# A change to a kernel

A Trainium2 kernel in raw Bass. Each change is traced through the code before it is run; then its result is given, and at the end why.

## The inputs

From the reference program:

~~~python
D_MODEL = 1024
BATCH = 1
SEQ = 256
DEPTH = 1
CHUNK = 64
P_DIM = 256
SB_HEAD_DIM = 64
SB_WIDTH = 3 * D_MODEL // 8
SB_HEADS = SB_WIDTH // SB_HEAD_DIM
SB_QBLOCK = 128
ML_HEADS = 4
ML_WIDTH = 3 * D_MODEL // 8
ML_HEAD_DIM = ML_WIDTH // ML_HEADS
CONV_K = 4
SGU_WIDTH = D_MODEL - SB_WIDTH - ML_WIDTH
SGU_GROUPS = 4
SGU_GROUP_DIM = SGU_WIDTH // SGU_GROUPS
SGU_BLOCK = 128
IN_SPLITS = (SB_WIDTH, SB_WIDTH, SB_WIDTH, ML_WIDTH, ML_WIDTH, ML_WIDTH, ML_WIDTH, ML_HEADS, ML_HEADS, SGU_WIDTH, SGU_WIDTH)
N_IN = 3 * SB_WIDTH + 4 * ML_WIDTH + 2 * ML_HEADS + 2 * SGU_WIDTH
N_GROUPS = 4
EXPERTS_PER_GROUP = 8
N_EXPERTS = N_GROUPS * EXPERTS_PER_GROUP
TOP_K = 2
D_EXPERT = D_MODEL // 4
MOE_BLOCK = 512
EPS = 1e-6
F32 = jnp.float32
CONV_WIDTH = D_MODEL
CONV_TAPS = 31
DIFF_HEADS = 8
DIFF_HEAD_DIM = 64
DIFF_V_DIM = 2 * DIFF_HEAD_DIM
QK_WIDTH = DIFF_HEADS * 2 * DIFF_HEAD_DIM
ATTN_WIDTH = DIFF_HEADS * DIFF_V_DIM
ROPE_THETA = 500000.0
Q_BLOCK = 128
TOP_K_2 = 8
def setup_inputs(seed=0):
    out = dict(first_inputs(seed))
    for name, value in second_inputs(seed + 1).items():
        if name != "x":
            out[name + "_2"] = value
    return out
def setup_inputs(seed=0):
    import zlib
    import numpy as np
    out = dict(_drawn_inputs(seed))
    spreads = {}
    factors = {'conv_b': 3.664,
     'igate_b': 46.644,
     'sgu_ln_b': 3.869,
     'router_gb': 3.415,
     'router_eb': 2.961,
     'ple_norm_g': 2.904,
     'norm1_g_2': 2.667,
     'conv_dw_b_2': 4.176,
     'conv_ln_g_2': 3.118,
     'conv_ln_b_2': 7.364,
     'b_pw2_2': 5.397,
     'q_norm_g_2': 4.268,
     'k_norm_g_2': 5.502,
     'lambda_q1_2': 124.96,
     'lambda_k1_2': 124.312,
     'lambda_q2_2': 7.469,
     'lambda_k2_2': 4.346,
     'subln_g_2': 2.757}
    for name, (base, spread) in spreads.items():
        noise = np.random.default_rng([zlib.crc32(name.encode()), seed]).standard_normal(out[name].shape)
        drawn = base * np.exp(spread * noise) if base else spread * noise
        out[name] = __import__('jax').numpy.asarray(drawn.astype(out[name].dtype))
    for name, factor in factors.items():
        out[name] = (out[name] * factor).astype(out[name].dtype)
    return out
~~~

## The kernel

This version passes the check below. Parts that the changes do not touch are left out, as marked.

~~~python
import contextlib
import math
import numpy as np
import concourse.bass as bass
from concourse import mybir
F32 = mybir.dt.float32
I32 = mybir.dt.int32
BF16 = mybir.dt.bfloat16
F32R = mybir.dt.float32r
ALU = mybir.AluOpType
ACT = mybir.ActivationFunctionType
AX = mybir.AxisListType
P = 128
T = 256
TT = T // P
D = 1024
KC = D // P
EPS = 1e-6
RING = 6
SLOT = KC * 512
SBW, SBH, SBD = 384, 6, 64
MLW, MLH, MLD = 384, 4, 96
SGW, SGG, SGD = 256, 4, 64
CONV_K = 4
TAPS = 31
AH, AD = 8, 64
# ... lines 27 to 56 left out
    before = eng.value_load(m.lst[0:1, 2 * m.N - 1:2 * m.N], min_val=0, max_val=MAX_EXTRA * m.N)
# ... lines 58 to 61 left out
def moe_sp(sp, m, ev, start=True):
# ... lines 63 to 99 left out
def moe_act(act, m, ev, ps):
# ... lines 101 to 106 left out
    def one(g, r):
# ... lines 108 to 114 left out
        act.activation(m.ys[:, 0:512], ps[:, BD, :], ACT.Copy, scale=m.sc[:, 1:2]).then_inc(ev(m.p + "ya"), 1)
# ... lines 116 to 154 left out
        dve.tensor_scalar(m.S, m.iota[:, T:2 * T], m.sc[:, 0:1], None, ALU.is_equal).then_inc(ev(m.p + "S"), 1)
# ... lines 156 to 245 left out
def route_lists_dve(dve, m, ev, ps):
# ... lines 247 to 255 left out
    dve.tensor_copy(m.count, b[:, 2 * E:3 * E])
    dve.drain()
    dve.tensor_scalar(m.pos, m.pos, -1.0, None, ALU.add)
    c = m.count.rearrange("p (n h) -> p n h", h=2)
# ... lines 260 to 286 left out
def build_program(nc, A, out):
    ctx = contextlib.ExitStack()
    with ctx:
        def sb(name, shape, dt=F32):
            return ctx.enter_context(nc.sbuf_tensor(name, shape, dt))
        sems = {}
        def ev(name):
            if name not in sems:
                sems[name] = nc.alloc_semaphore(name=name)
            return sems[name]
        def renew():
            old = [name for name in sems if not name.startswith("w_in")]
            nc.clear_and_free_semaphores([sems.pop(name) for name in old])
        BIG, FAR = 1e30, 3e38
        loose = dict(allow_small_or_imprecise_dtypes=True)
        ring = sb("ring", [P, RING, SLOT])
        x_tm = sb("x_tm", [P, TT, D])
        hn_tm = sb("hn_tm", [P, TT, D])
        hT = sb("hT", [P, KC, T])
        ident = sb("ident", [P, P])
        ntri = sb("ntri", [P, P])
        nones = sb("nones", [P, P])
        sel4 = sb("sel4", [MLH, MLH, P])
        selq = sb("selq", [P, P])
        rows = sb("rows", [N_ROWS, P])
        cols = sb("cols", [P, N_ROWS])
        rows96 = sb("rows96", [40, MLD])
        cols96 = sb("cols96", [MLD, 40])
        gate_w = sb("gate_w", [P, KC, 2 * MLH])
        gate_b = sb("gate_b", [MLH, 2])
        stat = sb("stat", [P, 64])
        eps_c = sb("eps_c", [P, 1])
        EPSC = eps_c[:, 0:1]
        parts = sb("parts", [P, TT, D], F32R)
        slot_tok = sb("slot_tok", [P, T], F32R)
        mod = nc.dram_tensor("mod", [1, 6 * D], F32, kind="Internal").ap()
# ... lines 323 to 328 stand in the diff
        tri = sb("tri", [P, P])
        lst = sb("lst", [1, 320], I32)
        ps = ctx.enter_context(nc.psum_tensor("ps", [P, 8, 512], F32))
        WORK = 16032
        work = sb("work", [P, WORK])
        def carver(at=0):
            at = [at]
            def take(name, shape):
                n = 1
                for d in shape[1:]:
                    n *= d
                v = work[0:shape[0], at[0]:at[0] + n]
                at[0] += n
                assert at[0] <= WORK, (name, at[0])
                if len(shape) == 3:
                    v = v.rearrange("p (a b) -> p a b", a=shape[1])
                if len(shape) == 4:
                    v = v.rearrange("p (a b c) -> p a b c", a=shape[1], b=shape[2])
                return v
            return take
        mb = carver()
        qaT = mb("qaT", [P, 3, T])
        kaT = mb("kaT", [P, 3, T])
        va = mb("va", [P, TT, SBW])
        convbuf = mb("convbuf", [P, 2 * MLH * (T + CONV_K - 1)])
        cT = convbuf[0:MLD].rearrange("p (j t) -> p j t", j=2 * MLH)
        qkT = mb("qkT", [MLD, 2 * MLH, T])
        vba = mb("vba", [P, TT, MLH, MLD + 1])
        ob = mb("ob", [P, TT, MLW])
        uv = mb("uv", [P, TT, 2, SGW])
# ... lines 359 to 361 left out
        scratch = mb("scratch", [P, TT, D])
# ... lines 363 to 371 left out
        def moe_buffers(prefix, E):
# ... lines 373 to 381 left out
            m.count = take("count", [P, E])
# ... lines 383 to 385 left out
            m.tok3 = take("tok3", [P, 3 * TT, D // 2]).bitcast(BF16)
# ... lines 387 to 393 left out
            m.ys = take("ys", [P, D])
# ... lines 395 to 398 left out
            m.view_d = lambda slot: slot_view(slot, 4, D)
# ... lines 400 to 404 left out
        bc1 = m1.take("bc1", [P, D])
# ... lines 406 to 414 left out
        pg = m1.take("pg", [P, TT, D])
# ... lines 416 to 419 left out
        def load_d(w):
            def load(eng, slot, h, e, sem):
                eng.dma_start(slot_view(slot, 4, D)[:, 2 * h:2 * h + 2, :],
# ... lines 423 to 431 left out
        v_tm = mc("v_tm", [P, TT, D])
        gc = mc("gc", [P, TT, D])
# ... lines 434 to 437 left out
        qg = mc("qg", [P, 2, AD])
        subg = mc("subg", [P, 2 * AD])
        lqk = mc("lqk", [P, 4, AD])
        st2 = mc("st2", [P, 128])
        rot = mc("rot", [P, 2, TT, 8])
        lnm = mc("lnm", [P, T])
        qk_sq = qT.rearrange("p a b -> p (a b)").rearrange("p (t d) -> p t d", t=TT)
        gc_c = gc.rearrange("p t d -> p (t d)").rearrange("p (c t) -> p c t", c=KC)
        aT = mc("aT", [P, 3 * P])
        q_tm, k_tm, o_tm = kT.rearrange("p a b -> p (a b)").rearrange("p (t d) -> p t d", t=TT), hn_tm, hn_tm
        ga = uT.rearrange("p a b -> p (a b)")[:, 0:TT * D].rearrange("p (t d) -> p t d", t=TT)
# ... lines 449 to 452 left out
        bcs = qT.rearrange("p a b -> p (a b)")[:, 0:D]
        posi = sb("posi", [P, TT], I32)
        roti = sb("roti", [P, TT * 8], I32)
        invf = sb("invf", [P, 8])
        m2 = moe_buffers("b_", 64)
        m2.incs = (16, 16, 32)
        bc2 = m2.take("bc2", [P, 3, D])
# ... lines 460 to 495 left out
            for par in range(2):
                for r, x in enumerate(m.slots[par]):
                    slot_total[x] += m.incs[r] * m.N // 2
                    slot_user[x] = (m.p + "acc", 1)
            n_loads += 3 * m.N
        L_IN = [add_load(colblock(w_in, c * 384, 384), KC, 384, "proj", n)
                for c, n in enumerate((5, 8, 10, 14, 18, 20, 22))]
        L_IN.append(add_load(colblock(w_in, 2696, 512), KC, 512, "proj", 24))
        L_ADA = [add_load(colblock(A["w_ada_2"][0], n * 512, 512), KC, 512, "ada_part", n + 1) for n in range(12)]
        L_OUT = [add_load(colblock(A["w_out"][0], n * 512, 512), KC, 512, "o_proj", 2 * n + 2) for n in range(2)]
        N_MIX = len(loads)
        add_moe(m1)
        L_PLE = [add_load(colblock(A["ple_gate_w"][0], n * 512, 512), KC, 512, "ple_g", 2 * n + 2) for n in range(2)]
        L_PROJ = add_load(A["ple_proj_w"][0].rearrange("(k p) n -> p k n", p=P), 2, D, "ple_p", 4)
        w_in2 = A["w_in_2"][0]
        def cols2(c, by, value):
            return add_load(colblock(w_in2, 512 * c, 512), KC, 512, by, value)
        L_A = [cols2(c, "u_proj", v) for c, v in ((0, 8), (2, 8), (1, 16), (3, 16))]
        L_QKV = [cols2(4 + c, "qkv", 2 * c + 2) for c in range(6)]
        L_G = [cols2(10 + c, "gates2", 2 * c + 2) for c in range(4)]
        L_PW = [add_load(colblock(A["w_pw2_2"][0], n * 512, 512), KC, 512, "pw", 2 * n + 2) for n in range(2)]
        L_O2 = [add_load(colblock(A["w_out_2"][0], n * 512, 512), KC, 512, "o2", 2 * n + 2) for n in range(2)]
        L_SGU = add_load(colblock(A["w_sh_gu_2"][0], 0, 512), KC, 512, "sh_gu", 4)
        L_SD = add_load(A["w_sh_down_2"][0].rearrange("(k p) n -> p k n", p=P), 2, D, "sh_d", 1)
        add_moe(m2)
        NUM = (7, 3)
        def load(sp, i):
            x = loads[i]
            if x["free"]:
# ... lines 525 to 539 stand in the diff
                kw = {} if gain is None else dict(scale=cols[:, gain + c:gain + c + 1])
                act.activation(hT[:, c, :], ps[:, 4 + c // 2, (c % 2) * T:(c % 2 + 1) * T], ACT.Copy, **kw)
            act.drain().then_inc(ev(done), 1)
        def scale_rows(dve, name, gain=None, out=hn_tm):
            dve.wait_ge(ev(name), 1)
            for t in range(TT):
                if gain is None:
                    dve.tensor_scalar(out[:, t, :], x_tm[:, t, :], stat[:, 4 + t:5 + t], None, ALU.mult)
                else:
                    dve.scalar_tensor_tensor(out[:, t, :], x_tm[:, t, :], stat[:, 4 + t:5 + t], gain, ALU.mult,
                                             ALU.mult)
        def arrived(pe, i):
            pe.wait_ge(ev(f"w_in{loads[i]['slot']}"), loads[i]["here"])
        def transposes(pe, src, bank0, name):
            for c in range(KC):
                for t in range(TT):
                    last = pe.transpose(ps[:, bank0 + c // 2, (c % 2) * T + t * P:(c % 2) * T + (t + 1) * P],
                                        src[:, t, c * P:(c + 1) * P], ident[:])
                if c % 2:
                    last.then_inc(ev(name), 1)
        with nc.Block() as first:
            @first.sync
            def _(sp):
                xv = A["x"][0].rearrange("(t p) d -> p t d", p=P)
                for t in range(TT):
                    sp.dma_start(x_tm[:, t, :], xv[:, t, :]).then_inc(ev("x_in"), 16)
                def rowdma(dst, src):
                    sp.dma_start(dst, src).then_inc(ev("rows_in"), 16)
                rowdma(rows[R_N1:R_N1 + 8, :], A["norm1_g"][0].rearrange("(c p) -> c p", p=P))
# ... lines 569 to 574 left out
                rowdma(rows96[0:32, :], A["conv_w"][0].rearrange("k (j c) -> (k j) c", c=MLD))
                rowdma(rows96[32:40, :], A["conv_b"][0].rearrange("(j c) -> j c", c=MLD))
# ... lines 577 to 587 left out
                sp.dma_start(bc1, A["norm2_g"].to_broadcast([P, D])).then_inc(ev("n2_in"), 16)
# ... lines 589 to 594 left out
                sp.dma_start(bc1, A["final_g"].rearrange("(a d) -> a d", a=1).to_broadcast([P, D])).then_inc(ev("fg_in"), 16)
# ... lines 596 to 600 left out
            @first.gpsimd
            def _(pool):
                pool.memset(ident[:], 0.0)
                pool.memset(ntri[:], -1.0)
                pool.memset(nones[:], -1.0)
                pool.memset(sel4[:], 0.0)
                pool.memset(selq[:], 0.0)
                pool.memset(eps_c[:], EPS)
                pool.drain()
                pool.affine_select(out=ident[:], in_=ident[:], compare_op=ALU.not_equal, fill=1.0, base=0,
                                   pattern=[[-1, P]], channel_multiplier=1)
                pool.affine_select(out=ntri[:], in_=ntri[:], compare_op=ALU.is_ge, fill=0.0, base=0,
                                   pattern=[[-1, P]], channel_multiplier=1)
                pool.affine_select(out=sel4[:], in_=sel4[:], compare_op=ALU.not_equal, fill=1.0, base=0,
                                   pattern=[[-1, MLH], [0, P]], channel_multiplier=1)
                sq = selq[:].rearrange("p (a c) -> p a c", a=4)
                pool.affine_select(out=selq[:], in_=selq[:], compare_op=ALU.not_equal, fill=1.0, base=0,
                                   pattern=[[0, P]], channel_multiplier=1)
                for j in range(1, 4):
                    pool.drain()
                    pool.affine_select(out=selq[:], in_=selq[:], compare_op=ALU.not_equal, fill=1.0, base=-32 * j,
                                       pattern=[[0, P]], channel_multiplier=1)
                pool.memset(cT[:, :, 0:CONV_K - 1], 0.0)
                pool.memset(vba[:, :, :, MLD:MLD + 1], 1.0)
                pool.memset(ones[:], 1.0)
                pool.memset(zero[:], 0.0)
                pool.iota(iota[:, 0:T], pattern=[[1, T]], base=0, channel_multiplier=0, **loose)
                pool.iota(iota[:, T:], pattern=[[1, T]], base=-OFF, channel_multiplier=0, **loose)
                pool.iota(tok[:], pattern=[[P, TT]], base=-OFF, channel_multiplier=1, **loose)
# ... lines 630 to 636 stand in the diff
                                       pattern=[[0, 2], [1, P]], channel_multiplier=-1).then_inc(
                                           ev("sb_masked") if strict else ev("ml_masked"), 1)
                def mod_row(n):
                    pool.wait_ge(ev("ada_out"), n + 1)
                    pool.dma_start(mod[:, n * 512:(n + 1) * 512], modst[:]).then_inc(ev("mod_out"), 16)
                for h in range(SBH):
                    pool.wait_ge(ev("sb_softplus"), h + 1)
                    keep_causal(spb[:, h % 2, :], True)
                    mod_row(2 * h)
                    pool.wait_ge(ev("sb_weights"), h + 1)
# ... lines 647 to 666 stand in the diff
                act.drain().then_inc(ev("cols_ready"), 1)
                for c in range(KC):
                    act.wait_ge(ev("h_T"), c // 2 + 1)
                    act.activation(hT[:, c, :], ps[:, c // 2, (c % 2) * T:(c % 2 + 1) * T], ACT.Copy,
                                   scale=cols[:, R_N1 + c:R_N1 + c + 1])
                act.drain().then_inc(ev("hT_ready"), 1)
                act.activation(stat[:, 16:24], cols[:, R_C:R_C + 8], ACT.Exp, scale=-1.0).then_inc(ev("c_exp"), 1)
                g = 0
                def take(dst, view, func=ACT.Copy, **kw):
                    nonlocal g
                    act.wait_ge(ev("proj"), g + 1)
                    act.activation(dst, view(ps[:, g % 4, :]), func, **kw).then_inc(ev("proj_evac"), 1)
                    g += 1
                for j in range(2):
                    take(gT[:, j, :], lambda b: b[0:MLH, 0:T], ACT.Identity, bias=gate_b[:, j:j + 1])
                for c in range(3):
                    take(qaT[:, c, :], lambda b: b[:, 0:T], ACT.Copy, scale=SBD ** -0.5)
                for c in range(3):
                    take(kaT[:, c, :], lambda b: b[:, 0:T])
                for t in range(TT):
                    take(va[:, t, :], lambda b: b[:, 0:SBW])
                for j in range(2 * MLH):
                    take(cT[:, j, CONV_K - 1:], lambda b: b[0:MLD, 0:T])
                for t in range(TT):
                    take(vba[:, t, :, 0:MLD], lambda b: b[:, 0:MLW].rearrange("p (h d) -> p h d", h=MLH))
                for t in range(TT):
                    take(ob[:, t, :], lambda b: b[:, 0:MLW], ACT.Sigmoid)
                for t in range(TT):
                    take(uv[:, t, :, :].rearrange("p a c -> p (a c)"), lambda b: b[:, :], ACT.Gelu_apprx_tanh)
                act.drain().then_inc(ev("proj_all"), 1)
                def conv_silu():
# ... lines 698 to 700 left out
                    act.dma_start(lnb[:, 0, :], A["sgu_ln_g"].to_broadcast([P, SGW])).then_inc(ev("sgu_in"), 16)
                    act.dma_start(lnb[:, 1, :], A["sgu_ln_b"].to_broadcast([P, SGW])).then_inc(ev("sgu_in"), 16)
                def gate_ln():
                    act.activation(gT[:, 2, :], gT[:, 1, :], ACT.Abs)
                    act.drain()
                    act.activation(gT[:, 3, :], gT[:, 2, :], ACT.Exp, scale=-1.0)
                    act.drain()
                    act.activation(gT[:, 4, :], gT[:, 3, :], ACT.Ln, bias=1.0).then_inc(ev("f_ln"), 1)
                def ada(n):
                    act.wait_ge(ev("ada_part"), n + 1)
                    if n >= 1:
                        act.wait_ge(ev("ada_bc"), n)
                    act.copy(adap[:], ps[:, 2, :]).then_inc(ev("ada_row"), 1)
                for h in range(SBH):
                    zb = ps[:, 4 + h % 2, 0:3 * P]
                    act.wait_ge(ev("sb_z"), h + 1)
                    if h >= 2:
                        act.wait_ge(ev("sb_softplus"), h - 1)
                    act.activation(spt[:, h % 2, :], zb, ACT.Abs)
                    act.drain()
                    act.activation(spt[:, h % 2, :], spt[:, h % 2, :], ACT.Exp, scale=-1.0)
                    act.drain()
                    act.activation(spt[:, h % 2, :], spt[:, h % 2, :], ACT.Ln, bias=1.0).then_inc(ev("sb_ln"), 1)
                    ada(2 * h)
                    act.wait_ge(ev("sb_r"), h + 1)
                    if h >= 2:
                        act.wait_ge(ev("sb_y"), h - 1)
                    act.activation(amt[:, h % 2, :], zb, ACT.Exp).then_inc(ev("sb_weights"), 1)
                    ada(2 * h + 1)
                    if h == 1:
                        gate_ln()
                    if h == 2:
                        conv_silu()
                    if h == 4:
                        act.wait_ge(ev("g_scan"), 1)
                        act.activation(gT[:, 6, :], gT[:, 6, :], ACT.Exp).then_inc(ev("g_exp"), 1)
# ... lines 737 to 751 stand in the diff
                    bb = ps[:, 6, (h % 2) * T:(h % 2 + 1) * T]
# ... lines 753 to 761 stand in the diff
                                   scale=cols[:, R_YG + c:R_YG + c + 1])
                act.drain().then_inc(ev("yT_ready"), 1)
                norm(act, "h1_ready", "rstd2")
                chunks_out(act, "h2_T", "h2T_ready")
                part_out(act, m1, ev, 0)
                act.wait_ge(ev("g_shift"), 1)
                for t in range(TT):
                    act.activation(gr[:, t, :], gl[:, t, :], ACT.Exp, accum_out=stat[:, 16 + t:17 + t])
                act.drain().then_inc(ev("g_expd"), 1)
                part_out(act, m1, ev, 1)
                act.wait_ge(ev("e_shift"), 1)
                act.activation(er, er, ACT.Exp).then_inc(ev("e_expd"), 1)
                part_out(act, m1, ev, 2)
                moe_act(act, m1, ev, ps)
                norm(act, "h3_ready", "rstd3")
                chunks_out(act, "h3_T", "h3T_ready", R_PLE)
                act.wait_ge(ev("p_T"), 1)
                act.copy(pT.rearrange("p a b -> p (a b)"), ps[:, 0, :]).then_inc(ev("pT_ready"), 1)
                for n in range(2):
                    for t in range(TT):
                        act.wait_ge(ev("ple_g"), 2 * n + t + 1)
                        act.activation(pg[:, t, n * 512:(n + 1) * 512], ps[:, 4 + 2 * n + t, :], ACT.Sigmoid).then_inc(
                            ev("ple_sig"), 1)
                norm(act, "h4_ready", "rstd4")
            @first.vector
            def _(dve):
                dve.wait_ge(ev("rstd1"), 1)
                dve.memset(gT[:, 7, :], 1.0)
                for t in range(TT):
                    dve.tensor_scalar(hn_tm[:, t, :], x_tm[:, t, :], stat[:, 4 + t:5 + t], None,
                                      ALU.mult).then_inc(ev("hn1"), 1)
                dve.wait_ge(ev("c_exp"), 1)
                dve.tensor_scalar_add(stat[:, 16:24], stat[:, 16:24], 1.0)
                dve.drain()
                dve.reciprocal(stat[:, 16:24], stat[:, 16:24])
                dve.drain()
                dve.tensor_tensor(cact[:], cols[:, R_C:R_C + 8], stat[:, 16:24], ALU.mult)
# ... lines 799 to 849 left out
                mean = stat[:, 32:40].rearrange("p (t g) -> p t g", t=TT)
                var = stat[:, 24:32].rearrange("p (t g) -> p t g", t=TT)
                sq = hn_tm[:, 0, 0:TT * SGW].rearrange("p (t g c) -> p t g c", t=TT, g=SGG)
                full = [P, TT, SGG, SGD]
                dve.tensor_reduce(mean, v4, AX.X, ALU.add)
                dve.drain()
                dve.tensor_scalar(mean, mean, 1.0 / SGD, None, ALU.mult)
# ... lines 857 to 861 left out
                dve.tensor_reduce(var, sq, AX.X, ALU.add).then_inc(ev("sgu_var"), 1)
                dve.wait_ge(ev("sgu_rstd"), 1)
# ... lines 864 to 866 left out
                dve.tensor_tensor(v3, v3, lnb[:, 0:1, :].to_broadcast([P, TT, SGW]), ALU.mult)
                dve.drain()
                dve.tensor_tensor(v3, v3, lnb[:, 1:2, :].to_broadcast([P, TT, SGW]), ALU.add).then_inc(ev("sgu_v"), 1)
# ... lines 870 to 873 left out
                for h in range(MLH):
# ... lines 875 to 878 left out
                    dve.scalar_tensor_tensor(spb[:, h % 2, :], ps[:, 4 + h % 2, 0:3 * P], MLD ** -0.5,
# ... lines 880 to 887 left out
                yc = hn_tm[:, :, SBW + MLW:D]
# ... lines 889 to 894 left out
                sumsq(stat[:, 24:26], yc, hn_tm[:, :, 0:SGW], None).then_inc(ev("yc_ss"), 1)
                dve.wait_ge(ev("yc_rstd"), 1)
                for t in range(TT):
                    dve.tensor_scalar(yc[:, t, :], yc[:, t, :], stat[:, 24 + t:25 + t], None, ALU.mult)
                dve.drain()
                dve.wait_ge(ev("sb_y"), SBH)
                ya = hn_tm[:, :, 0:SBW]
                for t in range(TT):
                    dve.tensor_copy(ya[:, t, :], ps[:, t, 0:SBW])
                dve.drain()
                sumsq(stat[:, 24:26], ya, hn_tm[:, :, SBW:SBW + MLW], None).then_inc(ev("ya_ss"), 1)
                dve.wait_ge(ev("ya_rstd"), 1)
                for t in range(TT):
                    dve.tensor_scalar(ya[:, t, :], ya[:, t, :], stat[:, 24 + t:25 + t], None, ALU.mult)
                dve.drain().then_inc(ev("ya_done"), 1)
                dve.wait_ge(ev("ml_y"), MLH)
                hb = hn_tm[:, :, SBW:SBW + MLW].rearrange("p t (h d) -> p t h d", h=MLH)
                den = stat[:, 40:48].rearrange("p (t h) -> p t h", t=TT)
                num = [ps[:, NUM[t], 0:MLH * (MLD + 1)].rearrange("p (h d) -> p h d", h=MLH) for t in range(TT)]
                for t in range(TT):
                    dve.tensor_copy(den[:, t, :], num[t][:, :, MLD])
# ... lines 916 to 920 left out
                dve.reciprocal(stat[:, 40:48], stat[:, 40:48])
                dve.drain()
                for t in range(TT):
                    dve.tensor_tensor(hb[:, t], num[t][:, :, 0:MLD], den[:, t, :].unsqueeze(2).to_broadcast([P, MLH, MLD]),
                                      ALU.mult)
                dve.drain()
                for t in range(TT):
                    dve.tensor_tensor(scratch[:, t, 0:MLW], hn_tm[:, t, SBW:SBW + MLW], hn_tm[:, t, SBW:SBW + MLW], ALU.mult)
                dve.drain()
                for t in range(TT):
                    dve.tensor_reduce(stat[:, 24 + 4 * t:28 + 4 * t],
                                      scratch[:, t, 0:MLW].rearrange("p (h d) -> p h d", h=MLH), AX.X, ALU.add)
                dve.drain().then_inc(ev("yb_ss"), 1)
                dve.wait_ge(ev("yb_rstd"), 1)
                for t in range(TT):
                    dve.tensor_tensor(hb[:, t], hb[:, t],
                                      stat[:, 24 + 4 * t:28 + 4 * t].unsqueeze(2).to_broadcast([P, MLH, MLD]), ALU.mult)
                dve.drain()
                dve.tensor_tensor(hn_tm[:, :, SBW:SBW + MLW], hn_tm[:, :, SBW:SBW + MLW], ob, ALU.mult)
# ... lines 940 to 947 left out
                scale_rows(dve, "rstd2", bc1)
# ... lines 949 to 989 left out
                dve.tensor_reduce(stat[:, 18:20], m1.gate, AX.X, ALU.add)
                dve.drain()
                dve.tensor_tensor(stat[:, 18:20], stat[:, 18:20], stat[:, 16:18], ALU.mult)
                dve.drain()
                dve.reciprocal(stat[:, 18:20], stat[:, 18:20])
                dve.drain()
                for t in range(TT):
                    dve.tensor_scalar(m1.gate[:, t, :], m1.gate[:, t, :], stat[:, 18 + t:19 + t], None, ALU.mult)
# ... lines 998 to 1005 left out
                scale_rows(dve, "rstd3")
# ... lines 1007 to 1017 left out
                scale_rows(dve, "rstd4", bc1, x_tm)
                dve.drain().then_inc(ev("x1_ready"), 1)
            @first.tensor
            def _(pe):
# ... lines 1022 to 1024 left out
                pe.transpose(ps[0:MLD, 7, 64:104], rows96[:], ident[0:40, 0:40]).then_inc(ev("rows_T"), 1)
# ... lines 1026 to 1041 left out
                for i, (kind, m) in enumerate([("T", P), ("T", P), ("tok", 0), ("T", MLD), ("T", MLD), ("tok", 0), ("tok", 0),
# ... lines 1043 to 1048 left out
                    else:
                        n = w.shape[2]
# ... lines 1051 to 1136 left out
                for t in range(TT):
                    for gg in range(SGG):
                        c = t * SGW + gg * SGD
                        last = pe.matmul(ps[:, 2, c:c + SGD], sgwT[:, gg, :], uv[:, t, 1, gg * SGD:(gg + 1) * SGD],
                                         start=True, stop=True)
                last.then_inc(ev("sgu_mix"), 1)
                def ml_y(h):
                    a = spb[:, h % 2, :]
                    o = slice(h * (MLD + 1), (h + 1) * (MLD + 1))
# ... lines 1146 to 1206 left out
        with nc.Block() as second:
            @second.sync
            def _(sp):
                def small(dst, src, name="c2_in"):
                    sp.dma_start(dst, src).then_inc(ev(name), 16)
                def vec(v, n=D):
                    return v.to_broadcast([P, n])
                small(bcn[:, 0:D], vec(A["norm1_g_2"]), "n3_in")
                small(bcn[:, D:2 * D], vec(mod[:, D:2 * D]), "n3_in")
                small(bcs, vec(mod[:, 0:D]), "n3_in")
# ... lines 1217 to 1221 left out
                small(qg[:, 0, :], vec(A["q_norm_g_2"], AD))
                small(qg[:, 1, :], vec(A["k_norm_g_2"], AD))
                small(subg, vec(A["subln_g_2"], 2 * AD))
                for j, nm in enumerate(("lambda_q1_2", "lambda_k1_2", "lambda_q2_2", "lambda_k2_2")):
                    small(lqk[:, j, :], vec(A[nm], AD))
# ... lines 1227 to 1232 left out
                sp.wait_ge(ev("at_s"), AH)
                sp.dma_start(bcu[:, 0, :], vec(A["b_pw2_2"])).then_inc(ev("bcu_in"), 16)
                sp.dma_start(bcu[:, 1, :], vec(mod[:, 2 * D:3 * D])).then_inc(ev("bcu_in"), 16)
                for i in L_PW + L_O2 + [L_SGU, L_SD]:
                    load(sp, i)
                moe_sp(sp, m2, ev)
                sp.wait_ge(ev("h5_ready"), 1)
                small(bc2[:, 0, :], vec(A["norm2_g_2"]), "n4_in")
                small(bc2[:, 1, :], vec(mod[:, 4 * D:5 * D]), "n4_in")
                small(bc2[:, 2, :], vec(mod[:, 3 * D:4 * D]), "n4_in")
                small(rw2, A["w_router_2"][0].rearrange("(k p) n -> p k n", p=P), "rw2_in")
                small(rb2, vec(A["router_bias_2"], 64), "rw2_in")
                sp.wait_ge(ev("h6_ready"), 1)
                sp.dma_start(bc2[:, 0, :], vec(mod[:, 5 * D:6 * D])).then_inc(ev("g2_in"), 16)
                moe_sp(sp, m2, ev, False)
                for t in range(TT):
                    for n in range(2):
                        sp.wait_ge(ev("out_ready"), 2 * t + n + 1)
                        sp.dma_start(out[0].rearrange("(t p) d -> p t d", p=P)[:, t, n * 512:(n + 1) * 512],
                                     out_tm[:, t, n * 512:(n + 1) * 512]).then_inc(ev("stored"), 16)
                sp.wait_ge(ev("stored"), 64)
            @second.gpsimd
            def _(pool):
                pool.memset(uT[:, :, 0:UPAD], 0.0)
                pool.memset(cmask, 0.0)
                for j in range(ROT):
                    pool.memset(invf[:, j:j + 1], float(np.float32(THETA) ** np.float32(-j / ROT)))
                pool.drain()
                blk = cmask.rearrange("p (a c) -> p a c", a=3)[:, 0:3:2, :]
# ... lines 1262 to 1267 stand in the diff
            def _(act):
                norm(act, None, "rstd5")
                act.wait_ge(ev("dw_T"), 1)
                act.copy(dwc.rearrange("p c k -> p k c"), ps[:, 0, 0:248].rearrange("p (k c) -> p k c", c=KC))
                act.copy(cc, ps[:, 0, 256:280])
                act.drain().then_inc(ev("dw_ready"), 1)
                chunks_out(act, "h5_T", "h5T_ready")
                for c in range(KC):
                    act.wait_ge(ev("u_proj"), 2 * c + 2)
                    act.activation(gc_c[:, c, :], ps[:, 2 * (c % 2) + 1, 0:T], ACT.Sigmoid)
                    act.copy(uT[:, c, UPAD:], ps[:, 2 * (c % 2), 0:T])
                    act.drain().then_inc(ev("u_out"), 1)
                for g in range(12):
                    act.wait_ge(ev("qkv"), g + 1)
                    dst = (q_tm, k_tm, v_tm)[g // 4]
                    act.copy(dst[:, g % 2, (g % 4) // 2 * 512:(g % 4) // 2 * 512 + 512], ps[:, 4 + g % 4, :]).then_inc(
                        ev("qkv_out"), 1)
                    if g == 3:
                        act.drain()
                        act.activation(qk_sq, q_tm, ACT.Square).then_inc(ev("qk_sq"), 1)
                act.drain()
                act.wait_ge(ev("ang"), 1)
                act.activation(rot.rearrange("p a t j -> p (a t j)"), rot.rearrange("p a t j -> p (a t j)"),
# ... lines 1291 to 1305 stand in the diff
                        act.copy(dst[:, c, :], ps[:, 4 + c // 2, (c % 2) * T:(c % 2 + 1) * T])
                    act.drain().then_inc(ev("qkT_ready"), 1)
                def weights(h):
                    act.wait_ge(ev("at_max"), h + 1)
                    for mp in range(2):
                        for t, (a, b) in enumerate(((0, P), (P, 3 * P))):
                            v = pbuf[:, h % 2, mp, a:b]
                            j = 4 * (h % 2) + 2 * mp + t
                            act.activation(v, v, ACT.Exp, scale=AD ** -0.5, bias=st2[:, 72 + j:73 + j],
                                           accum_out=st2[:, 80 + j:81 + j])
                    act.drain().then_inc(ev("at_p"), 1)
                def gate_out(g):
                    act.wait_ge(ev("gates2"), g + 1)
                    dst = (gc, ga)[g // 4]
                    act.copy(dst[:, g % 2, (g % 4) // 2 * 512:(g % 4) // 2 * 512 + 512], ps[:, g % 2, :]).then_inc(
                        ev("gates2_out"), 1)
                weights(0)
                act.wait_ge(ev("cen"), 1)
                act.activation(gc_c, convT, ACT.Square).then_inc(ev("c_sq"), 1)
                for h in range(AH):
                    if h + 1 < AH:
                        weights(h + 1)
                    if h == 0:
                        act.wait_ge(ev("c_ss"), 1)
                        act.activation(lnm, ps[:, 1, 0:T], ACT.Ln, scale=1.0 / D, bias=EPSC)
                        act.drain()
                        act.activation(lnm, lnm, ACT.Exp, scale=-0.5).then_inc(ev("c_rstd"), 1)
                    gate_out(h)
                    act.wait_ge(ev("at_T"), h + 1)
                    act.copy(aT, ps[:, 2, 0:3 * P]).then_inc(ev("at_Te"), 1)
                    if h == 0:
                        act.wait_ge(ev("c_norm"), 1)
                        for c in range(KC):
# ... lines 1339 to 1348 stand in the diff
                norm(act, "h5_ready", "rstd6")
                chunks_out(act, "h6_T", "h6T_ready")
                part_out(act, m2, ev, 0)
                for t in range(TT):
                    act.wait_ge(ev("router2"), t + 1)
                    act.activation(scr[:, t, :], ps[:, t, 0:64], ACT.Sigmoid).then_inc(ev("scores"), 1)
                part_out(act, m2, ev, 1)
                for k in range(2):
                    act.wait_ge(ev("sh_gu"), k + 1)
                    act.activation(shs[:, k, :], ps[:, 4 + k, 0:T], ACT.Silu).then_inc(ev("sh_silu"), 1)
                part_out(act, m2, ev, 2)
                moe_act(act, m2, ev, ps)
            @second.vector
            def _(dve):
                def modulated(name, bc, sc, sh):
                    dve.scalar_tensor_tensor(sc, sc, 1.0, bc, ALU.add, ALU.mult)
                    dve.drain()
                    scale_rows(dve, name, sc)
                    dve.drain()
                    for t in range(TT):
                        dve.tensor_tensor(hn_tm[:, t, :], hn_tm[:, t, :], sh, ALU.add)
                dve.wait_ge(ev("n3_in"), 48)
                modulated("rstd5", bcn[:, 0:D], bcn[:, D:2 * D], bcs)
                dve.drain().then_inc(ev("hn5_ready"), 1)
                dve.wait_ge(ev("c2_in"), 16 * 14)
                dve.wait_ge(ev("c2_consts"), 1)
                posf = st2[:, 66:68]
                dve.tensor_copy(posf, posi[:])
                dve.drain()
# ... lines 1378 to 1380 left out
                turns = st2[:, 96:112].rearrange("p (t j) -> p t j", t=TT)
# ... lines 1382 to 1400 left out
                lp = st2[:, 64:66]
# ... lines 1402 to 1420 left out
                def qk_norm(j, x):
                    dve.wait_ge(ev("qkv_out"), 4 * j + 4)
                    xs = x[:].rearrange("p t (g d) -> p (t g) d", d=AD)
                    s32 = st2[:, 32 * j:32 * j + 32]
                    dve.wait_ge(ev("qk_sq"), j + 1)
                    dve.tensor_reduce(s32, qk_sq.rearrange("p t (g d) -> p (t g) d", d=AD), AX.X, ALU.add).then_inc(
                        ev("qk_ss"), 1)
                    dve.wait_ge(ev("qk_rstd"), j + 1)
                    dve.tensor_tensor(xs, xs, s32.unsqueeze(2).to_broadcast([P, 32, AD]), ALU.mult)
                    dve.drain()
                    dve.tensor_tensor(xs, xs, qg[:, j:j + 1, :].to_broadcast([P, 32, AD]), ALU.mult)
# ... lines 1432 to 1434 left out
                    for t in range(TT):
                        xt = x[:, t, :].rearrange("p (g d) -> p g d", d=AD)
# ... lines 1437 to 1451 left out
                qk_norm(1, k_tm)
                dve.wait_ge(ev("lam_exp"), 1)
                nlam = st2[:, 68:69]
# ... lines 1455 to 1458 left out
                def maxima(h):
                    dve.wait_ge(ev("at_s"), h + 1)
                    for mp in range(2):
                        for t, (a, b) in enumerate(((0, P), (P, 3 * P))):
                            j = 4 * (h % 2) + 2 * mp + t
                            dve.tensor_tensor_reduce(out=pbuf[:, h % 2, mp, a:b], in0=ps[:, 4 + 2 * (h % 2) + mp, a:b],
                                                     in1=cmask[:, a:b], scale=1.0, scalar=-3e38, op0=ALU.add, op1=ALU.max,
                                                     accum_out=st2[:, 72 + j:73 + j])
                    j = 72 + 4 * (h % 2)
                    dve.drain()
                    dve.tensor_scalar(st2[:, j:j + 4], st2[:, j:j + 4], -AD ** -0.5, None, ALU.mult).then_inc(ev("at_max"), 1)
                maxima(0)
                dve.wait_ge(ev("c_sum"), 1)
                dve.tensor_scalar(lnm, ps[:, 0, 0:T], 1.0 / D, None, ALU.mult)
# ... lines 1473 to 1475 left out
                for h in range(AH):
# ... lines 1477 to 1486 left out
                    dve.reciprocal(st2[:, j:j + 4], st2[:, j:j + 4])
                    dve.drain()
                    dve.tensor_scalar(st2[:, j + 2:j + 4], st2[:, j + 2:j + 4], nlam, None, ALU.mult)
                    dve.drain()
                    for t, (a, b) in enumerate(((0, P), (P, 3 * P))):
                        p1 = pbuf[:, h % 2, 1, a:b]
                        dve.tensor_scalar(p1, p1, st2[:, j + 2 + t:j + 3 + t], None, ALU.mult)
                    dve.drain()
                    for t, (a, b) in enumerate(((0, P), (P, 3 * P))):
                        p0, p1 = pbuf[:, h % 2, 0, a:b], pbuf[:, h % 2, 1, a:b]
                        last = dve.scalar_tensor_tensor(p0, p0, st2[:, j + t:j + t + 1], p1, ALU.mult, ALU.add)
# ... lines 1498 to 1505 left out
                    dve.tensor_reduce(st2[:, 0:16].rearrange("p (t h) -> p t h", t=TT)[:, :, h], osq, AX.X, ALU.add)
                dve.drain().then_inc(ev("o_ss"), 1)
                of = o_tm[:].rearrange("p t (h d) -> p (t h) d", d=2 * AD)
                gf = ga[:].rearrange("p t (h d) -> p (t h) d", d=2 * AD)
                dve.wait_ge(ev("o_rstd"), 1)
                dve.tensor_tensor(of, of, st2[:, 0:16].unsqueeze(2).to_broadcast([P, 16, 2 * AD]), ALU.mult)
                dve.drain()
                dve.tensor_tensor(of, of, subg.unsqueeze(1).to_broadcast([P, 16, 2 * AD]), ALU.mult)
# ... lines 1514 to 1538 left out
                modulated("rstd6", bc2[:, 0, :], bc2[:, 1, :], bc2[:, 2, :])
# ... lines 1540 to 1578 left out
                dve.tensor_reduce(stat[:, 18:20], m2.gate, AX.X, ALU.add)
                dve.drain()
                dve.reciprocal(stat[:, 18:20], stat[:, 18:20])
                dve.drain()
                for t in range(TT):
                    dve.tensor_scalar(m2.gate[:, t, :], m2.gate[:, t, :], stat[:, 18 + t:19 + t], ROUTED_SCALE, ALU.mult, ALU.mult)
# ... lines 1585 to 1601 left out
            def _(pe):
# ... lines 1603 to 1634 left out
                for j, x in enumerate((q_tm, k_tm)):
# ... lines 1636 to 1640 left out
                def scores(h):
                    if h >= 2:
                        pe.wait_ge(ev("at_max"), h - 1)
                    for mp in range(2):
                        b, bank = AD * mp, ps[:, 4 + 2 * (h % 2) + mp, :]
                        q, k = qT[b:b + AD, h, :], kT[b:b + AD, h, :]
# ... lines 1647 to 1655 left out
                    product(ps[:, g % 2, :], tok_tile(g % 2), lambda k: w[:, k, :], "gates2")
# ... lines 1657 to 1725 left out
def kernel(**inputs):
# ... lines 1727 to 1732 left out
    for name in INPUTS:
        a = _np.ascontiguousarray(inputs[name])
        arrays["in_" + name] = a
        aps[name] = nc.dram_tensor("in_" + name, a.shape, _mybir.dt.from_np(a.dtype), kind="ExternalInput").ap()
    out = nc.dram_tensor("out_x", (1, T, D), F32, kind="ExternalOutput").ap()
# ... lines 1738 to 1740 left out
~~~

## The check

Each version is built for the chip and then run in the instruction-level simulator with its race detector on. The run must end, and the outputs must be finite and agree with the reference within bounds. A version can fail by a data race, a semaphore race, a deadlock, NaN or inf, wrong values, a read of memory that it has not written, or a refusal by the build. The simulator fills memory that was never written with NaN and refuses most reads of bytes that still belong to an earlier tile.

## Change 1, to the kernel above

~~~diff
--- before.py
+++ after.py
@@ -323,6 +323,7 @@
         cact = sb("cact", [P, KC])
         crep = sb("crep", [P, KC, 32])
         iota = sb("iota", [P, 2 * T])
+        mhalf = sb("mhalf", [P, 32])
         tok = sb("tok", [P, TT])
         ones = sb("ones", [P, 192])
         zero = sb("zero", [P, P])
@@ -525,15 +526,19 @@
                 sp.wait_ge(ev(x["free"][0]), x["free"][1])
             sp.dma_start(x["dst"], x["src"]).then_inc(ev(f"w_in{x['slot']}"), 16)
         def norm(act, ready, name):
-            act.preload_act_table(ACT.Ln)
             if ready:
                 act.wait_ge(ev(ready), 1)
             for t in range(TT):
                 act.activation(parts[:, t, :], x_tm[:, t, :], ACT.Square, accum_out=stat[:, t:t + 1])
-            act.drain()
-            act.activation(stat[:, 2:4], stat[:, 0:2], ACT.Ln, scale=1.0 / D, bias=EPSC)
-            act.drain()
-            act.activation(stat[:, 4:6], stat[:, 2:4], ACT.Exp, scale=-0.5).then_inc(ev(name), 1)
+            act.drain().then_inc(ev(name + "_ss"), 1)
+        def root(pool, out, sums, width, ready, name, count=1):
+            pool.wait_ge(ev(ready), count)
+            pool.tensor_scalar(out, sums, 1.0 / width, EPS, ALU.mult, ALU.add)
+            pool.drain()
+            pool.tensor_tensor(out, out, mhalf[:, 0:out.shape[1]], ALU.pow)
+            pool.drain().then_inc(ev(name), 1)
+        def norm_root(pool, name):
+            root(pool, stat[:, 4:6], stat[:, 0:2], D, name + "_ss", name)
         def chunks_out(act, name, done, gain=None):
             for c in range(KC):
                 act.wait_ge(ev(name), c // 2 + 1)
@@ -630,7 +635,9 @@
                 pool.drain()
                 pool.affine_select(out=tri[:], in_=ones[:, 0:P], compare_op=ALU.is_ge, fill=0.0, base=-1,
                                    pattern=[[1, P]], channel_multiplier=-1)
+                pool.memset(mhalf[:], -0.5)
                 pool.drain().then_inc(ev("consts"), 1)
+                norm_root(pool, "rstd1")
                 def keep_causal(buf, strict):
                     blk = buf.rearrange("p (a c) -> p a c", a=3)[:, 0:3:2, :]
                     pool.affine_select(out=blk, in_=blk, compare_op=ALU.is_ge, fill=0.0, base=-1 if strict else 0,
@@ -647,20 +654,25 @@
                     keep_causal(amt[:, h % 2, :], True)
                     mod_row(2 * h + 1)
                 for h in range(MLH):
+                    if h == 2:
+                        root(pool, stat[:, 24:32], stat[:, 24:32], SGD, "sgu_var", "sgu_rstd")
                     pool.wait_ge(ev("ml_decay"), h + 1)
                     keep_causal(dmt[:, h % 2, :], False)
+                root(pool, stat[:, 24:26], stat[:, 24:26], SGW, "yc_ss", "yc_rstd")
+                root(pool, stat[:, 24:26], stat[:, 24:26], SBW, "ya_ss", "ya_rstd")
+                root(pool, stat[:, 24:32], stat[:, 24:32], MLD, "yb_ss", "yb_rstd")
+                norm_root(pool, "rstd2")
                 pool.wait_ge(ev("h2_ready"), 1)
                 moe_pool(pool, m1, ev)
+                norm_root(pool, "rstd3")
+                norm_root(pool, "rstd4")
             @first.scalar
             def _(act):
                 act.wait_ge(ev("consts"), 1)
                 act.wait_ge(ev("x_in"), 32)
                 for t in range(TT):
                     act.activation(parts[:, t, :], x_tm[:, t, :], ACT.Square, accum_out=stat[:, t:t + 1])
-                act.drain()
-                act.activation(stat[:, 2:4], stat[:, 0:2], ACT.Ln, scale=1.0 / D, bias=EPSC)
-                act.drain()
-                act.activation(stat[:, 4:6], stat[:, 2:4], ACT.Exp, scale=-0.5).then_inc(ev("rstd1"), 1)
+                act.drain().then_inc(ev("rstd1_ss"), 1)
                 act.wait_ge(ev("rows_T"), 1)
                 act.copy(cols[:], ps[:, 7, 0:N_ROWS])
                 act.copy(cols96[:], ps[0:MLD, 7, 64:104])
@@ -737,15 +749,7 @@
                 act.wait_ge(ev("g_T"), 1)
                 act.copy(gcol, ps[:, 2, 0:16].rearrange("p (t c) -> p t c", t=TT))
                 act.drain().then_inc(ev("gcol_ready"), 1)
-                def rstd(n, ready, name, width):
-                    act.preload_act_table(ACT.Ln)
-                    act.wait_ge(ev(ready), 1)
-                    act.activation(stat[:, 24:24 + n], stat[:, 24:24 + n], ACT.Ln, scale=1.0 / width, bias=EPSC)
-                    act.drain()
-                    act.activation(stat[:, 24:24 + n], stat[:, 24:24 + n], ACT.Exp, scale=-0.5).then_inc(ev(name), 1)
                 for h in range(MLH):
-                    if h == 2:
-                        rstd(8, "sgu_var", "sgu_rstd", SGD)
                     act.wait_ge(ev("ml_m"), h // 2 + 1)
                     if h >= 2:
                         act.wait_ge(ev("ml_p"), h - 1)
@@ -753,9 +757,6 @@
                     act.activation(dmt[:, h % 2, 0:T], bb, ACT.Exp, bias=gcol[:, 0, h:h + 1])
                     act.activation(dmt[:, h % 2, T:T + P], bb[:, P:T], ACT.Exp, bias=gcol[:, 1, h:h + 1])
                     act.drain().then_inc(ev("ml_decay"), 1)
-                rstd(2, "yc_ss", "yc_rstd", SGW)
-                rstd(2, "ya_ss", "ya_rstd", SBW)
-                rstd(8, "yb_ss", "yb_rstd", MLD)
                 for c in range(KC):
                     act.wait_ge(ev("y_T"), c // 2 + 1)
                     act.activation(hT[:, c, :], ps[:, 4 + c // 2, (c % 2) * T:(c % 2 + 1) * T], ACT.Copy,
@@ -1262,6 +1263,11 @@
                 pool.affine_select(out=blk, in_=blk, compare_op=ALU.is_ge, fill=-1e30, base=0,
                                    pattern=[[0, 2], [-1, P]], channel_multiplier=1)
                 pool.drain().then_inc(ev("c2_consts"), 1)
+                norm_root(pool, "rstd5")
+                for j in range(2):
+                    root(pool, st2[:, 32 * j:32 * j + 32], st2[:, 32 * j:32 * j + 32], AD, "qk_ss", "qk_rstd", j + 1)
+                root(pool, st2[:, 0:16], st2[:, 0:16], 2 * AD, "o_ss", "o_rstd")
+                norm_root(pool, "rstd6")
                 pool.wait_ge(ev("h6_ready"), 1)
                 moe_pool(pool, m2, ev)
             @second.scalar
@@ -1291,15 +1297,9 @@
                                ACT.Sin).then_inc(ev("rot_ready"), 1)
                 act.wait_ge(ev("lam_dot"), 1)
                 act.activation(st2[:, 64:66], st2[:, 64:66], ACT.Exp).then_inc(ev("lam_exp"), 1)
-                for j in range(2):
-                    s32 = st2[:, 32 * j:32 * j + 32]
-                    act.preload_act_table(ACT.Ln)
-                    act.wait_ge(ev("qk_ss"), j + 1)
-                    if j == 0:
-                        act.activation(qk_sq, k_tm[:], ACT.Square).then_inc(ev("qk_sq"), 1)
-                    act.activation(s32, s32, ACT.Ln, scale=1.0 / AD, bias=EPSC)
-                    act.drain()
-                    act.activation(s32, s32, ACT.Exp, scale=-0.5).then_inc(ev("qk_rstd"), 1)
+                act.wait_ge(ev("qk_ss"), 1)
+                act.activation(qk_sq, k_tm[:], ACT.Square).then_inc(ev("qk_sq"), 1)
+                act.wait_ge(ev("qk_ss"), 2)
                 for j, dst in enumerate((qT, kT)):
                     for c in range(KC):
                         act.wait_ge(ev("qk_T"), 4 * j + c // 2 + 1)
@@ -1339,10 +1339,6 @@
                             act.activation(convT[:, c, :], convT[:, c, :], ACT.Silu, scale=cc[:, KC + c:KC + c + 1],
                                            bias=cc[:, 2 * KC + c:2 * KC + c + 1])
                         act.drain().then_inc(ev("s_ready"), 1)
-                act.wait_ge(ev("o_ss"), 1)
-                act.activation(st2[:, 0:16], st2[:, 0:16], ACT.Ln, scale=1.0 / (2 * AD), bias=EPSC)
-                act.drain()
-                act.activation(st2[:, 0:16], st2[:, 0:16], ACT.Exp, scale=-0.5).then_inc(ev("o_rstd"), 1)
                 for gt in (ga, gc):
                     act.activation(gt, gt, ACT.Sigmoid).then_inc(ev("gates_sig"), 1)
                 chunks_out(act, "y2_T", "y2T_ready")
~~~

### Trace

1. The hunks in diff order:
 - An SBUF tensor `mhalf` [P, 32] is added.
 - `norm` loses its Ln/Exp, both drains and the table preload. It now drains into `<name>_ss`. `root` and `norm_root` are added on the Pool queue.
 - Pool sets `mhalf` before `consts`, then runs `norm_root(pool, "rstd1")`.
 - Pool takes the sgu, yc, ya and yb roots, then rstd2 before `moe_pool(m1)` and rstd3 and rstd4 after it. ScalarE's own rstd1 chain goes.
 - ScalarE's `rstd` helper and its four calls go.
 - Second block: Pool takes rstd5, two qk roots on `st2[:, 0:64]`, the o root on `st2[:, 0:16]`, and rstd6.
 - ScalarE's qk loop becomes a wait, a Square and a wait.
 - ScalarE's o block goes: `wait_ge(ev("o_ss"), 1)`, Ln, drain, Exp.

2. Are `root`'s operands legal? They are `stat`, `st2` and `mhalf`, all SBUF, so the ban on GpSimd touching PSUM is not met. Shapes: `stat[:, 4:6]` takes `mhalf[:, 0:2]`, the eight-wide sums take 0:8, the o sums 0:16, and qk 0:32, which is exactly the width of `mhalf`. The Trainium skill does not say whether Pool's `tensor_tensor` takes `ALU.pow`; that stays a small open risk. Arithmetic: (sum/width + EPS)^-0.5 equals Exp(-0.5·Ln(sum/width + EPS)), with a positive base. The widths D, SGD, SGW, SBW, MLD, AD and 2·AD match the removed calls. `mhalf` costs 128 bytes per partition.

3. Who writes `mhalf` before its first read? `pool.memset(mhalf[:], -0.5)`, then `pool.drain().then_inc(ev("consts"), 1)`, then `norm_root`. Inside `root` a drain stands between `tensor_scalar` and `tensor_tensor`, and the increment sits on a second drain, which waits for the engine to go idle. That closes the Pool side.

4. First block, rstd1. ScalarE waits for `consts` and `x_in`, squares, and drains into `rstd1_ss`. Pool has already incremented `consts`, so there is no cycle. Pool writes `stat[:, 4:6]` and increments `rstd1`, for which VectorE waits. Pool's head loop starts afterwards and needs only later events.

5. First block, the MLH loop. Trips 0 and 1: Pool waits for `ml_decay` 1 and 2, which ScalarE produces without sgu. Trip 2: Pool waits for `sgu_var`, which VectorE increments before its `for h in range(MLH)` loop. VectorE then gets `sgu_rstd` and goes on. ScalarE at h=2 waits for `ml_p` 1 itself, so removing its `rstd` call leaves `dmt` guarded. Trip 3 needs `ml_decay` 4. The yc, ya and yb roots then run in VectorE's printed order, each in place on `stat[:, 24:...]` between a `_ss` and a `_rstd` wait. No cycle is found, and no unordered access to these columns.

6. rstd2 to rstd4. `rstd2_ss` follows `h1_ready`; Pool handles it before `h2_ready`, whose producer must use rstd2. rstd3 follows `moe_pool`, and ScalarE reaches `norm(act, "h3_ready", ...)` after `moe_act`. Does ScalarE's next write of `stat[:, 0:2]` meet Pool's read? VectorE waits for the preceding rstd before the chain that leads to the next ready event, so the read is already done.

7. Second block, qk. VectorE's reduce writes `st2[:, 0:32]` and increments `qk_ss` to 1. Pool waits for 1 and ScalarE waits for 1, then squares `k_tm` into `qk_sq`. At j=1, VectorE writes `st2[:, 32:64]` and `qk_ss` reaches 2. Pool waits for `j + 1` = 2. `qk_sq` is a view of `qT`, which ScalarE next writes by copies, so a wait on the second reduce is needed: `act.wait_ge(ev("qk_ss"), 2)` supplies it. VectorE had waited for `qk_sq` 2, so the Square had finished as well.

8. The o block. Pool waits for `o_ss`, updates `st2[:, 0:16]`, and VectorE waits for `o_rstd`; the values are ordered. What left ScalarE's queue, however, is a wait and a drain that stood before `for gt in (ga, gc): act.activation(gt, gt, ACT.Sigmoid)`. Which writes of `ga` and `gc` did that drain cover?

9. `gate_out(g)` does `act.copy(dst[:, g % 2, (g % 4) // 2 * 512 : ... + 512], ps[:, g % 2, :])` with `dst = (gc, ga)[g // 4]`.
 - g=0 writes `gc[:, 0, 0:512]`. The `s_ready` drain at h=0 follows it.
 - g=4 writes `ga[:, 0, 0:512]`.
 - g=6 writes `ga[:, 0, 512:1024]`.
 - g=7 writes `ga[:, 1, 512:1024]`.

 Last trip, h=7: `weights` is skipped because h+1 is not below 8, so its drain is absent. `gate_out(7)` runs, then `act.wait_ge(ev("at_T"), 8)`, then `act.copy(aT, ...)`. The loop ends and `Sigmoid` reads all of `ga` as the next instruction on this queue. In trip 6, `weights(7)` and its drain come before `gate_out(6)`, so no drain on ScalarE follows g=6 either.

10. Could another line order the copy of g=7 before the Sigmoid?
 - The copy increments `gates2_out` to 8, but ScalarE does not wait for it.
 - `at_T` 8 comes from PE transposes of the attention weights. Bank 2 receives them, while the gates use banks 0 and 1, so the printed lines give them no need of `gates2_out` 8.
 - The PE and VectorE loop bodies are partly left out, so a hidden wait cannot be fully excluded.
 - The aT copy in between is a queue neighbour, not a completion wait.

 Formerly `act.drain()` between Ln and Exp sat in this gap, and `o_ss` came only after all heads.

11. Is queue order enough on ScalarE? The Trainium skill calls the engine strict FIFO, which is issue order. It also says of VectorE that a same-engine read after write needs a semaphore, and measures a stale ScalarE accumulator output read as the next op's scale; its measured VectorE case goes away with one intervening op, so silicon might survive here. The kernel drains before dependent ScalarE reads elsewhere, for example `if g == 3: act.drain()` ahead of squaring `q_tm`, and between the two `lnm` activations. With a race detector on, a write of `ga[:, 1, 512:1024]` followed by an unfenced read and overwrite of the same bytes is an unordered pair.

12. Remaining places. After the Sigmoids, `chunks_out` waits for `y2_T`. rstd6 follows `h5_ready`, and Pool reaches it after the o root and before `h6_ready`; no cycle. The rstd5 root comes after `c2_consts`, with `mhalf` set in the previous block.

13. Weighing. Values and Pool hand-offs trace cleanly, and no deadlock is found. The fault met first is the lost drain: `gate_out(7)`, and likely `gate_out(6)`, against the Sigmoid on `ga`. It lies in program order, so no lucky schedule removes it from the detector's view. The forecast is a data race on `ga`, with hidden waits and the legality of `pow` as the residual doubt.

Verdict before the run: it fails with a data race (chance of passing: 20 in 100).

### Result

The version failed with a data race.

~~~text
RaceCondition: Single-core race (core 0)
READ(work) without proper synchronization with prior op WRITE(work) which is Activation instruction #318, but this READ is only synchronized with Activation instructions through #317.
Prior Instruction I-4442 : ACT TensorCopy wait:S[gates2]>=8 out=[dt.float32@work_set+1536:[[16032, 128], [1, 512]]] in=[dt.float32@ps_set+512:[[4096, 128], [1, 512]]]  update:S[gates2_out]++1
Current Instruction I-4445 : ACT Activation out=[dt.float32@work_set:[[16032, 128], [1, 2048]]] in=[dt.float32@work_set:[[16032, 128], [1, 2048]], 0, 1, 0] func=ActivationFunctionType.Sigmoid  update:S[gates_sig]++1
~~~

## Trying a fix

Steps 8 to 10 found it. I-4442 is `gate_out(7)`: `gates2` 8, offset 1536, 512 elements. I-4445 is the Sigmoid over the 2048 of `ga`. Synchronization through #317 leaves only #318 bare, which corrects step 9's suspicion of g=6. The removed drain must stand again before the Sigmoids.

~~~diff
--- before.py
+++ after.py
@@ -1340,4 +1340,5 @@
                                            bias=cc[:, 2 * KC + c:2 * KC + c + 1])
                         act.drain().then_inc(ev("s_ready"), 1)
+                act.drain()
                 for gt in (ga, gc):
                     act.activation(gt, gt, ACT.Sigmoid).then_inc(ev("gates_sig"), 1)
~~~

The drain completes every earlier ScalarE copy before either Sigmoid touches `ga` or `gc`, and the roots stay on Pool. It waits for no other engine, so it adds no deadlock. The dropped `o_ss` wait lets the Sigmoids start earlier; the printed lines show no reader of either gate buffer that this could overtake. A later fault in the tail, at `rstd6` or in a left-out loop line, may still have been hidden, so a small doubt remains. Chance of passing: 86 in 100.

The patched version passed the check.

The run confirms that the drain ends the race and that no later fault was hidden from the check; the patched version was not run on a chip. The patch cures the fault and keeps every root on Pool. The drain also waits for the last `aT` copy, which the Sigmoids do not need; `act.wait_ge(ev("gates2_out"), 8)` there would wait only for the gate copies, untested. "step 9's suspicion of g=6" belongs to step 13. "only #318 bare" holds for `ga`; the later `aT` copy is uncovered too, but writes elsewhere.

## Why change 1 failed

The message supplies the rule: earlier queue position alone does not order a read after a write on ScalarE. In the passing kernel the `act.drain()` between the Ln and Exp of the `o_ss` block completed the last gate copy. The removed wait for `o_ss` probably ordered it as well, since the last head's output needs the `aT` copy that follows `gate_out(7)`; the lines of that chain are partly left out.

Harm on a chip is unclear: the Trainium skill's Vector engine page measures stale same-engine reads without a semaphore, but removes them with one intervening op on VectorE, and here the `aT` copy intervenes on ScalarE.

The trace in hindsight. The forecast was right, and by the true cause, found in steps 9 and 10. Step 13 is false in "and likely `gate_out(6)`": that copy is issued before the one the message names, and the read is synchronized up to there. Steps 10 and 11 rested partly on left-out PE lines and on a guess about the detector; the message settles both for `gate_out(7)`. The patched version's pass settles in the simulator the doubt over `ALU.pow` on Pool and over a cycle among the new Pool waits; on a chip neither was run.

To carry over. When a block of work moves to another engine, list each drain and each wait that leaves with it, and check which unrelated earlier accesses on the old queue it was ordering before later instructions there.
